# A change to a kernel

A Trainium2 kernel in raw Bass. Each change is traced through the code before it is run; then its result is given, and at the end why.

## The inputs

From the reference program:

~~~python
D_MODEL = 2048
BATCH = 1
SEQ = 256
DEPTH = 1
CTX_LEN = 256
GRID_W = 64
ATTN_HEADS = 8
ATTN_HEAD_DIM = 64
ATTN_VALUE_DIM = 2 * ATTN_HEAD_DIM
ATTN_WIDTH = ATTN_HEADS * ATTN_VALUE_DIM
QK_WIDTH = 2 * ATTN_HEADS * ATTN_HEAD_DIM
ROPE_THETA = 10000.0
Q_BLOCK = 128
POOL_WINDOWS = (2, 4, 8, 16)
POOL_GROUPS = len(POOL_WINDOWS)
POOL_WIDTH = D_MODEL // 2
POOL_GROUP_DIM = POOL_WIDTH // POOL_GROUPS
N_BRANCHES = 2
D_FF = 4 * D_MODEL
EPS = 1e-6
Q_OFF = 0
K_OFF = Q_OFF + QK_WIDTH
V_OFF = K_OFF + QK_WIDTH
P_OFF = V_OFF + ATTN_WIDTH
G_OFF = P_OFF + POOL_WIDTH
IN_WIDTH = G_OFF + N_BRANCHES * D_MODEL
DEPTH_2 = 2
N_MIXERS = 3
HEAD_DIM = 64
ROPE_DIM = HEAD_DIM // 4
ROPE_THETA_2 = 500000.0
NORM_EPS = 1e-5
A_HEADS = D_MODEL // HEAD_DIM
A_KV_HEADS = A_HEADS // 8
A_GROUP = A_HEADS // A_KV_HEADS
A_WIDTH = A_HEADS * HEAD_DIM
A_KV_WIDTH = A_KV_HEADS * HEAD_DIM
A_IN = 2 * A_WIDTH + 2 * A_KV_WIDTH
A_WINDOW = 128
A_QBLOCK = 128
B_HEADS = D_MODEL // HEAD_DIM
def setup_inputs(seed=0):
    out = dict(first_inputs(seed))
    for name, value in second_inputs(seed + 1).items():
        if name != "x":
            out[name + "_2"] = value
    return out
def setup_inputs(seed=0):
    import zlib
    import numpy as np
    out = dict(_drawn_inputs(seed))
    spreads = {}
    factors = {'q_norm_w': 4.414,
     'k_norm_w': 3.638,
     'lambda_q1': 8.0,
     'lambda_q2': 3.935,
     'norm_w_2': 8.0,
     'final_norm_w_2': 2.784,
     'a_sinks_2': 8.0,
     'b_cmp_k_pos_2': 8.0,
     'b_cmp_k_w1_2': 3.632,
     'b_cmp_k_w2_2': 3.637,
     'b_cmp_v_pos_2': 6.603}
    for name, (base, spread) in spreads.items():
        noise = np.random.default_rng([zlib.crc32(name.encode()), seed]).standard_normal(out[name].shape)
        drawn = base * np.exp(spread * noise) if base else spread * noise
        out[name] = __import__('jax').numpy.asarray(drawn.astype(out[name].dtype))
    for name, factor in factors.items():
        out[name] = (out[name] * factor).astype(out[name].dtype)
    return out
~~~

## The kernel

This version passes the check below. Parts that the changes do not touch are left out, as marked.

~~~python
from contextlib import ExitStack
import concourse.bass as bass
import concourse.mybir as mybir
import numpy as np
F32, F32R, I32 = mybir.dt.float32, mybir.dt.float32r, mybir.dt.int32
ACT = mybir.ActivationFunctionType
ALU = mybir.AluOpType
AX = mybir.AxisListType
P = 128
D = 2048
KT = D // P
NW = 512
UK = 4
L = 256
# ... lines 15 to 19 left out
HD = 64
# ... lines 21 to 26 left out
PHASES = [("front", 32, 48), ("att", 32, 8), ("up", 16, 8), ("wo", 16, 4),
          ("mlp", 128, 48), ("a_in", 20, 5), ("a_z", 16, 4), ("a_out", 16, 4), ("b_att", 29, 8), ("b_z", 16, 4),
          ("b_out", 16, 4)]
UNIT, GROUP = {}, {}
UNITS = _g = 0
for _name, _nu, _ng in PHASES:
    UNIT[_name], GROUP[_name] = UNITS, _g
    UNITS, _g = UNITS + _nu, _g + _ng
FRONT = [("u", 0), ("u", 1), ("k", 0), ("k", 1), ("q", 0), ("q", 1), ("v", 0), ("v", 1)]
FRONT_COLS = {"q": 0, "k": W1, "v": 2 * W1, "u": 3 * W1}
# ... lines 37 to 47 stand in the diff
for _u in range(UNITS):
    LOADS += ["plain"] + CONDITIONS_LOADED.get(_u, 0) * ["mod"]
LOAD_OF_UNIT = [n for n, kind in enumerate(LOADS) if kind == "plain"]
LOAD_OF_COND = [n for n, kind in enumerate(LOADS) if kind == "mod"]
BUILDS = [("front", 16), ("mix", 8), ("mlp", 8), ("hidden", 32),
          ("a", 8), ("b", 8)]
BUILD = {}
_b = 0
for _name, _nb in BUILDS:
    BUILD[_name] = _b
    _b += _nb
RMS = {"rows": 0, "att1": 1, "mlp": 25, "a": 26, "b": 27, "final": 28}
# ... lines 60 to 72 left out
def plus(base, step, i):
    return base if i is None else base + step * i
def dit_kernel(nc, a, out):
    ctx = ExitStack()
    sb = lambda n, s, d=F32: ctx.enter_context(nc.sbuf_tensor(n, s, d))
    sem = lambda n: ctx.enter_context(nc.semaphore(n))
    v3 = lambda ap, n: ap.rearrange("p (t n) -> p t n", n=n)
    raw = sb("raw", [P, 4, UK, NW])
    whi = sb("whi", [P, 2, UK, NW], F32R)
    wlo = sb("wlo", [P, 2, UK, NW], F32R)
# ... lines 83 to 86 left out
    qkv = sb("qkv", [P, 10240])
    with nc.sbuf_tensor("front", [P, 8192], F32), nc.sbuf_tensor("ghi", [P, KT, L], F32R) as ghi, \
# ... lines 89 to 101 left out
    sel = sb("sel", [P, P + 2])
# ... lines 103 to 121 left out
    qk6 = v3(qkv[:, 0:6144], W1)
    v1 = v3(qkv[:, 6144:10240], W1)
# ... lines 124 to 128 left out
    cflat = sb("cflat", [P, 2 * KT + 30])
    cvec = cflat[:, 0:2 * KT].rearrange("p (k c) -> p k c", c=2)
# ... lines 131 to 138 left out
    slabT = rows[:, 2304:3072]
    orow, osq = v3(rows[:, 3840:4096], VD), rows[:, 3200:3328]
    modrow2 = rows[:, 3328:3840]
    upa, upb = v3(res[:, 0:1024], NW), v3(res[:, 1024:2048], NW)
    yacc = v3(big[:, 0:4096], D)
    gated_out = v3(qkv[:, 0:1024], NW)
# ... lines 145 to 151 stand in the diff
    causal, windowed = tab[:, 0:384], tab[:, 384:640]
    cmp_mask, cmp_any = tab[:, 640:670], tab[:, 670:672]
    norm, norm_q, norm_half = (silu_c[:, 0, 8 + T * n:8 + T * n + T] for n in range(3))
    sq_part = silu_c[:, 1, 8:16].rearrange("p (t n) -> p t n", t=T)
    mean_o, rstd_o = silu_c[:, 0, 14:15], silu_c[:, 0, 15:16]
    rope_t = [qkv[:, 9472 + 128 * n:9472 + 128 * (n + 1)] for n in range(4)]
    kv_a = v3(qkv[:, 0:1024], NW)
    items = lambda x, n: x.rearrange("p (c u n) -> p c u n", c=2, u=2)[:, :, :, 0:n]
    queries_of = lambda x: x.rearrange("p (g t j n) -> p g t j n", g=KVG, t=T, j=4)
    kT_a, qT_a = qkv[:, 1024:2048], qkv[:, 2048:6144]
    kv6 = v3(qkv[:, 0:3072], 1536)
    qT_b, kTs, kTw = qkv[:, 3072:7168], qkv[:, 7168:8192], qkv[:, 8192:9216]
# ... lines 164 to 168 left out
    ATTN["a"].update(
        qT=queries_of(qT_a), kT=(kT_a, kT_a), gate=qkv[:, 6144:7168], half=4 * [qkv[:, 7168:8192]], norm=qkv[:, 9216:9472],
        norm_w=qkv[:, 7168:7424].rearrange("p (t n) -> p t n", t=T),
        prob=[rows[:, 1040 * n:1040 * (n + 1)] for n in range(2)], probT=(rows[:, 2080:3104], qkv[:, 8192:9216]),
# ... lines 173 to 175 left out
    ATTN["b"].update(
        qT=queries_of(qT_b), kT=(kTs, kTw), gate=qkv[:, 9216:10240], half=half_b, norm=tab[:, 384:640],
# ... lines 178 to 185 left out
    w2c = qkv[:, 9216:9472].rearrange("p (w k n) -> p w k n", w=2, k=2)
    hx, hy, hz = (z2[0:60, 0, 256 * n:256 * (n + 1)] for n in range(3))
    hT, hT_wide = v3(z2[:, 0, 768:888], 60), v3(z2[:, 1, 0:960], 480)
    gT = qkv[:, 9984:10240]
# ... lines 190 to 192 left out
    fin_w, fin_junk = qkv[:, 3072:5120], v3(qkv[:, 5120:9216], D)
    acc = ctx.enter_context(nc.psum_tensor("acc", [P, 4, NW], F32))
    turn = ctx.enter_context(nc.psum_tensor("turn", [P, 2, NW], F32))
    aux = ctx.enter_context(nc.psum_tensor("aux", [P, 2, NW], F32))
    aux_flat = aux[:, :, :].rearrange("p b n -> p (b n)")
    turn_flat = turn[:, :, :].rearrange("p b n -> p (b n)")
    raw_in = [sem(f"raw_in{i}") for i in range(4)]
    hi_ready, lo_ready = sem("hi_ready"), sem("lo_ready")
    units_used, cond_used, shared_done = sem("units_used"), sem("cond_used"), sem("shared_done")
# ... lines 202 to 209 left out
    modcol_ready, modcol_taken = sem("modcol_ready"), sem("modcol_taken")
    modrow_ready, bias_in, c_in, rows_in = sem("modrow_ready"), sem("bias_in"), sem("c_in"), sem("rows_in")
# ... lines 212 to 218 left out
    cond_summed, ones_set = sem("cond_summed"), sem("ones_set")
# ... lines 220 to 242 left out
    def front_done(eng, p):
        (quarter, n) = divmod(p, 12)
        b, rows = FRONT_PRODUCTS[n]
        if FRONT[b][0] in "kv" and rows == 0:
            before = [c for c, r in FRONT_PRODUCTS[:n] if r == 0 and FRONT[c][0] in "kv"]
            eng.wait_ge(shared_done, 4 * quarter + len(before) + 1)
        else:
            eng.wait_ge(units_used, 2 * (8 * quarter + b) + 2)
    def chained(eng, signal):
        count = [0, 0]
        def link(ins, i=None):
            count[0] += 1
            ins.then_inc(signal, 1)
            eng.wait_ge(signal, plus(count[0], count[1], i))
        def looped(per, turns):
            count[1] = per
            start = count[0]
            def end():
                assert count[0] - start == per, (count[0] - start, per)
                count[0], count[1] = start + per * turns, 0
            return end
        return link, looped
    block = ctx.enter_context(nc.Block())
    @block.sync
    def _(sp):
        count = {"load": 0, "plain": 0, "mod": 0}
        def load(kind, src, narrow=False):
            n = count["load"]
            assert LOADS[n] == kind
            count["load"], count[kind] = n + 1, count[kind] + 1
            if n >= 4:
# ... lines 274 to 283 stand in the diff
            c = count["mod"]
# ... lines 285 to 291 stand in the diff
            load("mod", a["w_mod"][k * 512:(k + 1) * 512, c0:c0 + NW])
        def load_unit(src, narrow=False):
            u = count["plain"]
            load("plain", src, narrow)
            for _ in range(CONDITIONS_LOADED.get(u, 0)):
# ... lines 297 to 304 left out
        for _ in range(CONDITIONS_FIRST):
# ... lines 306 to 313 left out
        for j in range(4):
            for k in range(4):
                up = (a["w_b_up"], a["w_a_up"])[k // 2]
                load_unit(up[(k % 2) * 512:(k % 2 + 1) * 512, j * NW:(j + 1) * NW])
# ... lines 318 to 337 left out
        for half in range(2):
            for t, through in enumerate((final_act, final_dve)):
                cols = slice(half * W1, (half + 1) * W1)
                sp.wait_ge(through, half + 1)
                sp.dma_start(out[t * P:(t + 1) * P, cols], rows3[:, t, cols]).then_inc(out_sent, 16)
        sp.wait_ge(out_sent, 64)
    @block.gpsimd
    def _(pool):
# ... lines 346 to 385 left out
        pool.wait_ge(modcol_taken, 1 + CONDITIONS1 + 8)
        pool.memset(ones, 1.0).then_inc(ones_set, 1)
# ... lines 388 to 390 left out
        pool.wait_ge(acc_freed, GROUP["wo"])
# ... lines 392 to 423 left out
    def _(act):
        for signal in (head_sq, exp1):
            act.sem_inc(signal, 1)
        link, looped = chained(act, act_chain)
        def split_halves(first, n, i=None, per=0, loads=0):
            loads = loads or per
            for k, half in ((h // 2, h % 2) for h in range(first, first + n)):
                if k < UNITS:
                    n = LOAD_OF_UNIT[k]
                    if half == 0:
                        act.wait_ge(raw_in[n % 4], plus(16 * (n // 4 + 1), 4 * loads, i))
                    if k >= 2:
                        act.wait_ge(units_used, plus(2 * k - 3 + half, 2 * per, i))
                    on = slice(half * UK // 2, (half + 1) * UK // 2)
                    act.activation(whi[:, k % 2, on], raw[:, n % 4, on], ACT.Copy).then_inc(hi_ready, 1)
        def split(u, n, i=None, per=0, loads=0):
            split_halves(2 * u, 2 * n, i, per, loads)
# ... lines 441 to 444 left out
        def build(g, k, dst, scale=None, shift=None, i=None, per=0):
            bank = turn[:, g % 2, :]
            act.wait_ge(turned, plus(g + 1, per, i))
            out2 = dst[:, k:k + 2, :].rearrange("p k n -> p (k n)")
            if scale is None:
                act.activation(out2, bank, ACT.Copy).then_inc(hi_rounded, 1)
# ... lines 451 to 454 left out
            else:
# ... lines 456 to 461 left out
                act.activation(out2, mtmp[:, g % 2, :], ACT.Copy).then_inc(hi_rounded, 1)
# ... lines 463 to 467 left out
        act.activation(cols1[:, :], aux[:, 0, 0:P], ACT.Copy).then_inc(cols_ready, 1)
# ... lines 469 to 475 left out
        def copy_front_condition(m):
            act.wait_ge(cond_used, 4 * m + 4)
            act.wait_ge(modcol_ready, 1 + m)
            act.activation(modrow1, aux[:, 0, :], ACT.Copy).then_inc(modrow_ready, 1)
        def front_build(n):
# ... lines 481 to 489 left out
            for c in range(2):
                kt = 4 * quarter + 2 * pair + c
# ... lines 492 to 494 left out
            act.activation(dst.rearrange("p k n -> p (k n)"), mtmp[:, n % 2, :], ACT.Copy).then_inc(hi_rounded, 1)
        def take_product(p):
            front_done(act, p)
            act.activation(front_destination(p), banks(p), ACT.Copy).then_inc(acc_freed, 1)
        copy_front_condition(0)
        act.wait_ge(setup_turned, 2)
        act.activation(cols2[:, :], turn[:, 0, 0:V_END], ACT.Copy).then_inc(cols_ready, 1)
# ... lines 502 to 534 left out
        u0, g0 = UNIT["att"], GROUP["att"]
# ... lines 536 to 541 left out
        def copy_head(h):
            act.wait_ge(head_turned, h + 1)
            act.activation(heads[:, h, :], aux[:, 1, 256:512], ACT.Copy, scale=cols2[:, V_SUBLN:V_SUBLN + 1]).then_inc(headT_ready, 1)
        def round_up(g):
            src = dT[:, 2 * g:2 * g + 2, :] if g < 4 else heads[:, 2 * g - 8:2 * g - 6, :]
            act.wait_ge(units_used, 2 * (UNIT["up"] - 4 + 2 * (g // 4) + 1) + 2)
# ... lines 548 to 551 left out
            act.activation(xhi[:, 2 * g:2 * g + 2, :], src, ACT.Copy).then_inc(up_hi, 1)
        for h in range(HEADS1):
            act.wait_ge(slab_turned, 1 + (h + 1))
            act.activation(slabT, aux_flat[:, 0:768], ACT.Copy).then_inc(slabT_ready, 1)
# ... lines 556 to 561 left out
            def copy_probs(t):
                act.wait_ge(attn_turned, plus(t + 1, T, h))
                act.activation(probT, aux[:, 0, :], ACT.Copy).then_inc(attnT_ready, 1)
            def copy_output(t):
                act.wait_ge(head_out, plus(t + 1, T, h))
                act.activation(orow[:, t, :], aux[:, 1, 0:VD], ACT.Copy).then_inc(head_sq, 1)
# ... lines 568 to 584 left out
            act.wait_ge(modcol_ready, 1 + plus(CONDITIONS1, 1, h))
            act.wait_ge(cond_used, plus(COND["att"] + 4, 4, h))
            act.activation(modrow2, acc[:, 2, :], ACT.Copy).then_inc(modrow_ready, 1)
            copy_output(1)
            split(u0 + 5, 1, h, 4, 8)
        for g in range(4, 7):
# ... lines 591 to 600 stand in the diff
        u0 = UNIT["up"]
        for i in range(4):
# ... lines 603 to 611 stand in the diff
            for t in range(T):
                act.activation(junk[:, t, cols], res3[:, t, cols], ACT.Square, accum_out=sq_part[:, t, n:n + 1])\
                   .then_inc(sumsq_ready, 1)
        for n in range(4):
            split(UNIT["wo"] + 4 * n + 2, 1)
            if n == 0:
                build_mix(3)
            split(UNIT["wo"] + 4 * n + 3, 3)
            squares(n, GROUP["wo"] + n, rows3)
        act.wait_ge(rstd_ready, RMS["mlp"] + 1)
        for n in range(4):
            cols = slice(n * NW, (n + 1) * NW)
            act.activation(rows3[:, 0, cols], res3[:, 0, cols], ACT.Copy, scale=rstd[:, 0:1]).then_inc(normed_act, 1)
        for g in range(8):
            build(BUILD["mlp"] + g, 2 * g, xhi, lambda k: scale_x[:, k:k + 1], lambda k: shift_x[:, k:k + 1])
        def quarter(e, u0, b0, loads=16):
# ... lines 628 to 662 left out
        def copy_turned(name):
            act.wait_ge(flat_turned, FLAT[name] + 1)
            act.activation(FLAT_TO[name], turn_flat, ACT.Copy).then_inc(flat_copied, 1)
        def copy_norm(n, at):
            act.wait_ge(norm_turned, n + 1)
            act.activation(at["norm"], aux[:, 1, 0:L], ACT.Copy).then_inc(norm_copied, 1)
        u0 = UNIT["a_in"]
        for g in range(5):
# ... lines 671 to 683 left out
            if g == 0:
                act.wait_ge(norm_ready, 1)
                scaled(kv_a, banks(0), ACT.Copy, norm).then_inc(acc_freed, 1)
            else:
                scaled(q2[:, :, (g - 1) * NW:g * NW], banks(g), ACT.Copy, norm_q).then_inc(acc_freed, 1)
        def attention(name):
# ... lines 690 to 707 left out
            def copy_probs(q):
# ... lines 709 to 712 left out
                act.activation(at["probT"][q % 2][:, 0:2 * keys], turn[:, 0, 0:2 * keys], ACT.Copy).then_inc(probsT_ready[0], 1)
            def gate_tanhs(g):
                act.wait_ge(acc_freed, GROUP[at["z"]] + g + 1)
                act.wait_ge(taken, r0 + 2 * g)
                act.activation(at["gate"], at["half"][g], ACT.Tanh).then_inc(gate_tanh, 1)
            def outputs(n):
                g, t = divmod(n, T)
                act.wait_ge(taken, r0 + n + 1)
                act.activation(ghi[:, 4 * g:4 * g + 4, t * P:(t + 1) * P], v3(at["o"][n], P), ACT.Copy).then_inc(o_hi, 1)
# ... lines 722 to 747 left out
        u0, g0 = UNIT["b_att"], GROUP["b_att"]
        for n in range(4):
# ... lines 750 to 760 left out
            if n < 3:
                scaled(kv6[:, :, n * NW:(n + 1) * NW], banks(g0 + n), ACT.Copy, norm).then_inc(acc_freed, 1)
            else:
                act.activation(gT, banks(g0 + 3)[:, 0, 0:L], ACT.Copy).then_inc(gT_ready, 1)
        def step(kind, n):
# ... lines 766 to 769 left out
            elif kind == "hidden":
                act.wait_ge(hid_ready, n + 1)
                act.activation(hx, aux[0:60, 0, 0:256], ACT.Copy).then_inc(gelu_x, 1)
                act.wait_ge(gelu_arg, n + 1)
                act.activation(hy, hy, ACT.Tanh, scale=0.7978845608028654).then_inc(gelu_tanh, 1)
            elif kind == "turn_hidden":
                act.wait_ge(hT_turned, n + 1)
                if n == 0:
                    act.activation(hT, v3(aux[:, 1, 0:120], 60), ACT.Copy).then_inc(hT_ready, 1)
# ... lines 779 to 784 left out
            elif kind == "out":
# ... lines 786 to 791 left out
                else:
                    act.activation(v_all, aux[0:HG * NC, 0, 0:256], ACT.Copy).then_inc(cmp_stored, 1)
        for u in range(16):
# ... lines 795 to 800 left out
            if u % 4 == 3:
                group_done(u0 + 13 + u)
                scaled(q2[:, :, u // 4 * NW:(u // 4 + 1) * NW], banks(g0 + u // 4), ACT.Copy, norm_q).then_inc(acc_freed, 1)
# ... lines 804 to 811 left out
        for half in range(2):
            part = rows3[:, 0, half * W1:(half + 1) * W1]
            act.activation(part, part, ACT.Copy, scale=rstd[:, 0:1]).then_inc(final_act, 1)
    @block.vector
    def _(dve):
        dve.sem_inc(modcol_taken, 1)
        link, looped = chained(dve, dve_chain)
        bc = lambda ap, shape: ap.to_broadcast(shape)
        def split_halves(first, n, i=None, per=0):
            for k, half in ((h // 2, h % 2) for h in range(first, first + n)):
                if k < UNITS:
                    on = slice(half * UK // 2, (half + 1) * UK // 2)
                    dve.wait_ge(hi_ready, plus(2 * k + 1 + half, 2 * per, i))
                    dve.tensor_tensor(wlo[:, k % 2, on], raw[:, LOAD_OF_UNIT[k] % 4, on], whi[:, k % 2, on].bitcast(F32), ALU.subtract)\
                       .then_inc(lo_ready, 1)
        def split(u, n, i=None, per=0):
            split_halves(2 * u, 2 * n, i, per)
# ... lines 829 to 832 left out
        def build(g, k, hi, lo, scale=None, shift=False, i=None, per=0):
            dve.wait_ge(hi_rounded, plus(g + 1, per, i))
            bank = turn[:, g % 2, :]
# ... lines 836 to 838 left out
            elif scale is None:
                dve.tensor_tensor(flat(lo), bank, flat(hi).bitcast(F32), ALU.subtract).then_inc(xt_ready, 1)
# ... lines 841 to 845 left out
        def left_operand_of_conditions():
            sc = silu_c[:, :, :].rearrange("p c k -> p k c")
            dve.memset(cflat[:, 2 * KT:], 0.0).then_inc(modw_ready, 1)
            dve.tensor_copy(cvec, sc).then_inc(modw_ready, 1)
        def mean_of_blocks(sums, eps):
            dve.wait_ge(sumsq_ready, sums)
            link(dve.tensor_reduce(mean[:, 0:T], sq_part, AX.X, ALU.add))
            dve.tensor_scalar(mean[:, 0:T], mean[:, 0:T], 1.0 / D, eps, ALU.mult, ALU.add).then_inc(mean_ready, 1)
# ... lines 854 to 856 left out
        dve.tensor_scalar(mean[:, 0:4], lam[:, 4:8], 1.0 / D, EPS1, ALU.mult, ALU.add).then_inc(mean_ready, 1)
# ... lines 858 to 862 left out
        def take_front_condition(m):
            quarter, shift = divmod(m, 2)
            at = (0 if shift else 32) + 8 * quarter
            dve.wait_ge(modcol_ready, 1 + m + 1)
            dve.tensor_copy(modcol[:, at:at + 8], aux[:, 1, 0:8]).then_inc(modcol_taken, 1)
            if shift:
                k0, k1 = 4 * quarter, 4 * quarter + 4
                dve.wait_ge(modcol_taken, 1 + m + 1)
# ... lines 871 to 883 left out
        def add_product(p):
# ... lines 885 to 887 left out
            dve.tensor_tensor(dst, banks(p), dst, ALU.add).then_inc(acc_freed, 1)
        def tables():
# ... lines 890 to 914 left out
            dve.tensor_scalar(angk, angk, -1.0, float(np.float32(np.pi / 2)), ALU.mult, ALU.add).then_inc(sin_arg, 1)
        halves = lambda x: x.rearrange("p s (c f two d) -> p s c f two d", c=2, f=2, two=2)
        pairs_of = lambda x: x.rearrange("p s (c d) -> p s c d", c=2)
        def mean_squares(h, i):
# ... lines 919 to 921 left out
            dve.tensor_scalar(mean[:, 0:12], mean[:, 0:12], 1.0 / HD, EPS1, ALU.mult, ALU.add).then_inc(mean_ready, 1)
        def prepare(h, i, root):
# ... lines 924 to 934 left out
            dve.tensor_tensor(slab, slab, slab2, ALU.add).then_inc(slab_ready, 1)
# ... lines 936 to 968 left out
        u0 = UNIT["att"]
# ... lines 970 to 973 left out
        def head(h, i, last=False):
# ... lines 975 to 983 left out
            def output(t):
                root = RMS["att1"] + (2 if last else 3) + t
                dve.wait_ge(head_sq, 1 + (plus(t + 1, T, h)))
                link(dve.tensor_tensor_reduce(out=osq, in0=orow[:, t, :], in1=orow[:, t, :], scale=1.0, scalar=0.0, op0=ALU.mult,
                                              op1=ALU.add, accum_out=mean_o), i)
                dve.tensor_scalar(mean_o, mean_o, 1.0 / VD, EPS1, ALU.mult, ALU.add).then_inc(mean_ready, 1)
# ... lines 990 to 1012 left out
            dve.wait_ge(modcol_ready, 1 + plus(CONDITIONS1 + 1, 1, h))
            dve.tensor_copy(modcol[:, bass.ds(h * 8, 8)], acc[:, 3, 0:8]).then_inc(modcol_taken, 1)
# ... lines 1015 to 1021 left out
        dve.wait_ge(modcol_taken, 1 + CONDITIONS1 + 8)
        link(dve.tensor_tensor(scale_x[:, :], mc[:, 0, 16:32], cols1[:, 64:80], ALU.add))
        link(dve.scalar_tensor_tensor(scale_x[:, :], scale_x[:, :], 1.0, cols2[:, V_NORM2:V_NORM2 + KT], ALU.add, ALU.mult))
        dve.tensor_tensor(shift_x[:, :], mc[:, 0, 0:16], cols1[:, 48:64], ALU.add).then_inc(cond_ready, 1)
        low_up(7)
        def add_condition(b):
            if b == 0:
                dve.wait_ge(bias_in, 32)
            dve.wait_ge(modcol_ready, 1 + CONDITIONS1 + 8 + b + 1)
            part = (ga_b, gm_b)[b // 4][:, (b % 4) * NW:(b % 4 + 1) * NW]
            dve.tensor_tensor(part, aux[:, 1 if b < 4 else b % 2, :], part, ALU.add).then_inc(modcol_taken, 1)
# ... lines 1033 to 1038 stand in the diff
            ga = (slice(D + i * NW, D + (i + 1) * NW), slice(i * NW, (i + 1) * NW))
            def gated_sum(n, dst):
# ... lines 1041 to 1066 stand in the diff
            dve.tensor_tensor(res3[:, :, cols], res3[:, :, cols], gated_out, ALU.add).then_inc(acc_freed, 1)
            if n < 3:
                split_halves(2 * (u0 + 5) + 1, 1)
        mean_of_blocks(4 + 4 * T, EPS1)
        dve.wait_ge(rstd_ready, RMS["mlp"] + 1)
        for n in range(4):
            cols = slice(n * NW, (n + 1) * NW)
            dve.tensor_scalar(rows3[:, 1, cols], res3[:, 1, cols], rstd[:, 1:2], None, ALU.mult).then_inc(normed, 1)
        split(UNIT["mlp"] + 1, 1)
        for g in range(8):
            build(BUILD["mlp"] + g, 2 * g, xhi, xlo, shift=True)
# ... lines 1078 to 1112 stand in the diff
            split(u0 + 9, 1, e, 16)
# ... lines 1114 to 1126 stand in the diff
                split(u0 + 11 + 2 * n, 1, e, 16)
                group_done(u0 + 9 + 2 * n, e, 16)
                cols = slice(n * NW, (n + 1) * NW)
                part = yacc[:, :, cols]
# ... lines 1131 to 1138 stand in the diff
                    link(dve.tensor_tensor(part, part, bc(gm_b[:, cols].unsqueeze(1), [P, T, NW]), ALU.mult))
                    dve.tensor_tensor(res3[:, :, cols], res3[:, :, cols], part, ALU.add).then_inc(res_done, 1)
        def norms(n, root):
            dve.wait_ge(sumsq_ready, 4 + 4 * T + T * n)
            dve.tensor_scalar(mean[:, 0:T], lam[:, 6:8], 1.0 / D, EPS2, ALU.mult, ALU.add).then_inc(mean_ready, 1)
            dve.wait_ge(rstd_ready, root + 1)
# ... lines 1145 to 1147 left out
        with dve.Fori(0, 4) as e:
            end = looped(12, 4)
            quarter(e, UNIT["mlp"], GROUP["mlp"], BUILD["hidden"], 0, conditions=True)
            end()
        with dve.Fori(0, 3) as e:
            quarter(e, UNIT["mlp"] + 4 * 16, GROUP["mlp"] + 4 * 6, BUILD["hidden"] + 4 * 4, 8)
        quarter(None, UNIT["mlp"] + 7 * 16, GROUP["mlp"] + 7 * 6, BUILD["hidden"] + 7 * 4, 14, last=True)
# ... lines 1155 to 1159 left out
        def rotate(x, n_heads, i=None):
# ... lines 1161 to 1168 left out
            ins = dve.tensor_tensor(x2, tmp[2], tmp[3], ALU.add)
# ... lines 1170 to 1190 left out
        def attention(name):
# ... lines 1192 to 1199 left out
                dve.tensor_tensor(v3(at["half"][g], L), acc[:, 2:4, :].rearrange("p b (c n) -> p (b c) n", c=2),
                                  bc(at["norm"].unsqueeze(1), [P, 4, L]), ALU.mult).then_inc(acc_freed, 1)
# ... lines 1202 to 1220 left out
            def weigh(q):
# ... lines 1222 to 1224 left out
                total = s8[:, q % 2, 0:4]
# ... lines 1226 to 1232 left out
                dve.tensor_tensor(x, x, bc(total.unsqueeze(2), [P, 4, keys]), ALU.mult).then_inc(weighed, 1)
# ... lines 1234 to 1239 left out
            def outputs(n):
# ... lines 1241 to 1246 left out
                dve.tensor_tensor(v3(at["o"][n], P), v3(aux[:, n % 2, :], P), gate3[:, :, t * P:(t + 1) * P], ALU.mult)                   .then_inc(taken, 1)
            def outputs_low(n):
                g, t = divmod(n, T)
                tiles, tok = slice(4 * g, 4 * g + 4), slice(t * P, (t + 1) * P)
                dve.wait_ge(o_hi, r0 + n + 1)
                dve.tensor_tensor(glo[:, tiles, tok], v3(at["o"][n], P), ghi[:, tiles, tok].bitcast(F32), ALU.subtract)                   .then_inc(gated, 1)
            heads_cmp = lambda x: x.rearrange("p (h n) -> p h n", h=HG)
            def compressed_maxima(n):
# ... lines 1255 to 1257 left out
                if n >= 1:
                    dve.tensor_copy(cmp_pT, aux[0:HG * NC, n % 2, P:2 * P]).then_inc(cmp_pT_ready, 1)
# ... lines 1260 to 1274 left out
            for q in range(ns + 4):
# ... lines 1276 to 1290 left out
                elif name == "b" and q == ns:
                    dve.wait_ge(cmp_scored, ROUNDS + 1)
                    dve.tensor_copy(cmp_pT, aux[0:HG * NC, 0, P:2 * P]).then_inc(cmp_pT_ready, 1)
# ... lines 1294 to 1303 left out
        def add_output(name, n):
            part = res3[:, :, n * NW:(n + 1) * NW]
            dve.tensor_tensor(part, banks(GROUP[name] + n), part, ALU.add).then_inc(acc_freed, 1)
# ... lines 1307 to 1379 left out
        for half in range(2):
# ... lines 1381 to 1383 left out
    def _(pe):
        for signal, n in ((modcol_ready, 1), (slab_turned, 1)):
            pe.sem_inc(signal, n)
        def multiply(u, k, k_units, bank0, k_first=0, hi=xhi, lo=xlo, i=None, per=0, tiles=range(UK), used=True, tile=lambda kt: kt):
            for kk in tiles:
                if kk % 2 == 0:
                    pe.wait_ge(lo_ready, plus(2 * u + 1 + kk // 2, 2 * per, i))
                kt = k_first + UK * k + kk
                w_hi, w_lo = whi[:, u % 2, kk], wlo[:, u % 2, kk]
                for t in range(T):
                    bank = acc[:, bank0 + t, :]
# ... lines 1395 to 1402 left out
        def product(u0, g, k_units, k_first=0, hi=xhi, lo=xlo, built=None, i=None, per=0, g_count=0, g_per=0):
# ... lines 1404 to 1409 left out
        def condition(c, k, bank, i=None, per=0, loads=0):
            n = LOAD_OF_COND[c]
            pe.wait_ge(raw_in[n % 4], plus(16 * (n // 4 + 1), 4 * loads, i))
            for kk in range(UK):
                kt = UK * k + kk
                mm = pe.matmul(bank[32 * kk:32 * (kk + 1), :], cflat[:, 2 * kt:2 * kt + 32], raw[:, n % 4, kk],
                               start=k == 0, stop=k == 3, tile_position=(0, 32 * kk))
            mm.then_inc(cond_used, 1)
        def front_condition(c):
            if c % 4 == 0:
                pe.wait_ge(modrow_ready, c // 4)
            condition(COND["front"] + c, c % 4, aux[:, 0, :])
        def front_columns(m):
            pe.wait_ge(modrow_ready, m + 1)
            pe.wait_ge(modcol_taken, 1 + m)
            for s in range(4):
                mm = pe.matmul(aux[:, 1, 2 * s:2 * s + 2], modrow1[:, s * P:(s + 1) * P], sel[:, P:P + 2], start=True, stop=True)
            mm.then_inc(modcol_ready, 1)
        def front_rows(n):
# ... lines 1429 to 1431 left out
            for k in range(2):
                for t in range(T):
                    kt = 4 * quarter + 2 * pair + k
# ... lines 1435 to 1470 left out
        pe.transpose(aux[:, 0, 0:P], vec1, ident[:, :]).then_inc(setup_turned, 1)
# ... lines 1472 to 1522 left out
        u0, g0 = UNIT["att"], GROUP["att"]
# ... lines 1524 to 1530 left out
        def pool_product(g):
            if g == 0:
                pe.wait_ge(pool_in, 32)
            pe.wait_ge(modcol_taken, 1 + CONDITIONS1 + g)
# ... lines 1535 to 1539 left out
        for h in range(HEADS1):
# ... lines 1541 to 1551 left out
            def turn_probs(t):
                pe.wait_ge(attn1, plus(t + 1, T, h))
                for k in range(4):
                    mm = pe.transpose(aux[:, 0, k * P:(k + 1) * P], prob[:, 0, k * P:(k + 1) * P], ident[:, :])
                mm.then_inc(attn_turned, 1)
            def output(t):
# ... lines 1558 to 1561 left out
                for k in range(4):
                    mm = pe.matmul(aux[:, 1, 0:VD], probT[:, k * P:(k + 1) * P], v1[:, k, h * VD:(h + 1) * VD],
# ... lines 1564 to 1585 left out
            pe.wait_ge(modrow_ready, plus(CONDITIONS1 + 1, 1, h))
            pe.wait_ge(modcol_taken, 1 + plus(CONDITIONS1, 1, h))
            if h < 4:
                pe.wait_ge(y_ready, h + 1)
            for s in range(4):
                mm = pe.matmul(acc[:, 3, 2 * s:2 * s + 2], modrow2[:, s * P:(s + 1) * P], sel[:, P:P + 2],
                               start=True, stop=True)
# ... lines 1593 to 1606 stand in the diff
        for i in range(4):
            for k in range(4):
                if k % 2 == 0:
                    pe.wait_ge(acc_freed, g0 + 2 * i + k // 2 - 1)
# ... lines 1611 to 1623 stand in the diff
            for k in range(4):
                if n == 0:
                    built("mix")(k)
# ... lines 1627 to 1645 stand in the diff
                          ready=lambda g: pe.wait_ge(squared, plus(s0 + g // 2 + 1, 2, e)))
            if first:
                first_group("mlp", "mlp", rows3, ready=normed_rows)
            else:
                product(u0, 0, 4, built=built("mlp"), i=e, per=16, g_count=g0, g_per=6)
            pe.wait_ge(acc_freed, plus(g0, 6, e))
            for k in range(4):
                multiply(u0 + 4 + k, k, 4, 2, i=e, per=16)
                if last and k in (0, 3):
                    for b in (4, 5) if k == 0 else (6, 7):
                        sum_rows(b)
# ... lines 1657 to 1660 left out
            for tiles in ((0, 1, 2), (3,)):
                multiply(u0 + 8, 0, 2, 0, 0, hhi, hlo, e, 16, tiles=tiles)
                if tiles[0] == 0:
# ... lines 1664 to 1692 left out
        u0, g0 = UNIT["a_in"], GROUP["a_in"]
# ... lines 1694 to 1706 left out
        def multiply_gate(u, k, tiles):
            for kk in tiles:
                if kk % 2 == 0:
                    pe.wait_ge(lo_ready, 2 * u + 1 + kk // 2)
                kt = UK * k + kk
                for c in range(4):
                    bank = acc[:, 2 + c // 2, c % 2 * L:(c % 2 + 1) * L]
# ... lines 1714 to 1721 left out
        def multiply_out(name, i, tiles=range(UK)):
            n, k = OUT_ORDER[i]
            multiply(UNIT[name] + i, k, 4, 2 * ((GROUP[name] + n) % 2), 0, ghi, glo, tiles=tiles)
        def attention(name):
# ... lines 1726 to 1728 left out
            def fill(half):
                u, part = divmod(half, 2)
                tiles = (0, 1) if part == 0 else (2, 3)
# ... lines 1732 to 1788 left out
            def compressed(n):
                bank = aux[:, (n + 1) % 2, :]
# ... lines 1791 to 1854 left out
        u0, g1 = UNIT["b_att"], GROUP["b_att"]
# ... lines 1856 to 1867 left out
        for kt in range(KT):
            if kt % 8 == 0:
                pe.wait_ge(lo_ready, 2 * u + 1 + kt // 8)
# ... lines 1871 to 1927 left out
def shape_constants():
    f = np.float32
    sel = np.zeros((P, P + 2), f)
# ... lines 1931 to 1940 left out
    half = HD // 2
# ... lines 1942 to 1947 left out
        for tiles in (slice(0, 2), slice(2, 4)):
# ... lines 1949 to 1991 left out
~~~

## The check

Each version is built for the chip and then run in the instruction-level simulator with its race detector on. The run must end, and the outputs must be finite and agree with the reference within bounds. A version can fail by a data race, a semaphore race, a deadlock, NaN or inf, wrong values, a read of memory that it has not written, or a refusal by the build. The simulator fills memory that was never written with NaN and refuses most reads of bytes that still belong to an earlier tile. The race detector takes semaphore waits and drains, with what follows from them, as order. Queue order serves between TensorE's matmuls and transposes, except in the row-tile case below; on another engine it does not order a compute instruction's write after an earlier compute instruction's read, whatever the distance. It also counts as data races, when nothing orders them, two engines on one PSUM bank and 32-partition quadrant, reads included; two matmuls from different row tiles of one tiling mode into one bank and quadrant; and two Pool instructions in which different Q7 cores both read or both write the same 16 partitions, the cores being counted from each operand's start partition. A wait on an engine's compute instruction covers its earlier compute instructions. Most reads of SBUF or PSUM bytes last written under another tensor's name are refused, padding included.

## Change 1, to the kernel above

~~~diff
--- before.py
+++ after.py
@@ -37,11 +37,14 @@
 FRONT_CONDITIONS = (1, 1, 2, 2, 2, 0, 0, 0)
 FRONT_PRODUCTS = [(b, rows) for b, (name, _) in enumerate(FRONT) for rows in range(2 if name in "kv" else 1)]
 CONDITIONS1 = 8
-COND = {"front": 0, "att": 32, "up": 64, "mlp": 80}
+COND = {"front": 0, "att": 32, "sums": 64, "mlp": 80}
 CONDITIONS_FIRST = 8
-CONDITIONS_AT = [n for _ in range(3) for n in FRONT_CONDITIONS] + 8 * [0] + 48 * [1]
-CONDITIONS_MLP = (4, 8, 10, 12)
+CONDITIONS_AT = [n for _ in range(3) for n in FRONT_CONDITIONS] + 8 * [0] + 32 * [1]
+CONDITIONS_UP, CONDITIONS_WO, CONDITIONS_MLP = (1, 3, 5, 7, 9, 11, 13, 15), (1, 2, 3, 5, 6, 7, 9, 10), (4, 6, 11, 13)
 CONDITIONS_LOADED = {u + 2: n for u, n in enumerate(CONDITIONS_AT)}
+for _name, _at in (("up", CONDITIONS_UP), ("wo", CONDITIONS_WO)):
+    for _i in _at:
+        CONDITIONS_LOADED[UNIT[_name] + _i] = CONDITIONS_LOADED.get(UNIT[_name] + _i, 0) + 1
 for _e in range(4):
     CONDITIONS_LOADED.update({UNIT["mlp"] + 16 * _e + _i: 1 for _i in CONDITIONS_MLP})
 LOADS = CONDITIONS_FIRST * ["mod"]
@@ -145,7 +148,7 @@
     cond_sum, ones = qkv[:, 4096:6144], qkv[:, 8704:8832]
     mix_tile = lambda kt: 2 * (kt // 4) + kt % 2 + 8 * (kt % 4 // 2)
     ga_b, gm_b = qkv[:, 4096:6144], qkv[:, 6144:8192]
-    modrow3 = qkv[:, 8192:8704]
+    gate_sum = (qkv[:, 8192:8704], qkv[:, 8832:9344])
     hid = v3(rows[:, 0:2048], W1)
     q2, z2 = v3(big[:, 0:4096], D), v3(big[:, 4096:8192], D)
     kdup = z2[:, 0, 1024:2048].rearrange("p (t g n) -> p t g n", t=T, g=KVG)
@@ -274,10 +277,10 @@
                 before = LOADS[0:n - 3]
                 if before[-1] == "plain":
                     sp.wait_ge(lo_ready, 2 * before.count("plain"))
-                elif before.count("mod") <= COND["mlp"]:
+                elif before.count("mod") <= COND["sums"]:
                     sp.wait_ge(cond_used, before.count("mod"))
                 else:
-                    sp.wait_ge(cond_summed, before.count("mod") - COND["mlp"])
+                    sp.wait_ge(cond_summed, before.count("mod") - COND["sums"])
             to = raw[:, n % 4].rearrange("p k (c n) -> p (k c) n", n=P) if narrow else raw[:, n % 4]
             sp.dma_start(to, src.rearrange("(k p) n -> p k n", p=P)).then_inc(raw_in[n % 4], 16)
         def load_condition():
@@ -285,7 +288,7 @@
             k, b = c % 4, c // 4
             if c < COND["att"]:
                 c0 = (0 if b % 2 else D) + b // 2 * NW
-            elif c < COND["up"]:
+            elif c < COND["sums"]:
                 c0 = 3 * D + (b - 8) * NW
             else:
                 c0 = (2 * D, 5 * D)[(b - 16) // 4] + b % 4 * NW
@@ -591,10 +594,6 @@
             round_up(g)
         copy_head(7)
         round_up(7)
-        def copy_condition(b):
-            act.wait_ge(cond_used, COND["up"] + 4 * b + 4)
-            act.wait_ge(modcol_ready, 1 + CONDITIONS1 + 8 + b)
-            act.activation(modrow3, aux[:, 0, :], ACT.Copy).then_inc(modrow_ready, 1)
         def build_mix(i):
             for g in (2 * i, 2 * i + 1):
                 build(BUILD["mix"] + g, mix_tile(2 * g), ghi, lambda k: 0.5)
@@ -603,9 +602,7 @@
             split(u0 + 4 * i + 2, 2)
             if i:
                 build_mix(i - 1)
-            split(u0 + 4 * i + 4, 1)
-            copy_condition(i)
-            split(u0 + 4 * i + 5, 1)
+            split(u0 + 4 * i + 4, 2)
         def squares(n, group, junk):
             act.wait_ge(acc_freed, group + 1)
             cols = slice(n * NW, (n + 1) * NW)
@@ -1033,6 +1030,26 @@
         def build_mix(i):
             for g in (2 * i, 2 * i + 1):
                 build(BUILD["mix"] + g, mix_tile(2 * g), ghi, glo, lambda k: 0.5)
+        def sum_rows(total, c, k, tiles, i=None):
+            n = LOAD_OF_COND[c]
+            if tiles[0] == 0:
+                dve.wait_ge(raw_in[n % 4], plus(16 * (n // 4 + 1), 80, i))
+            for kk in tiles:
+                kt = UK * k + kk
+                x = cflat[:, 2 * kt:2 * kt + 1]
+                if kt == 0:
+                    ins = dve.tensor_scalar(total, raw[:, n % 4, kk], x, None, ALU.mult)
+                else:
+                    ins = dve.scalar_tensor_tensor(total, raw[:, n % 4, kk], x, total, ALU.mult, ALU.add)
+                if kk < UK - 1:
+                    link(ins, i)
+            if tiles[-1] == UK - 1:
+                ins.then_inc(cond_summed, 1)
+                dve.wait_ge(cond_summed, plus(c - COND["sums"] + 1, 4, i))
+        def split_and_sum(u, c):
+            for half in range(2):
+                split_halves(2 * u + half, 1)
+                sum_rows(gate_sum[c // 4 % 2], COND["sums"] + c, c % 4, (2 * half, 2 * half + 1))
         for i in range(4):
             u0 = UNIT["up"] + 4 * i
             cols = slice(i * NW, (i + 1) * NW)
@@ -1041,26 +1058,36 @@
                 for t in range(T):
                     ins = dve.scalar_tensor_tensor(dst[:, t, :], gates[:, t, ga[n]], 1.0, acc[:, 2 * n + t, :], ALU.add, ALU.mult)
                 return ins
-            split(u0 + 2, 2)
+            split_and_sum(u0 + 2, 2 * i)
+            split(u0 + 3, 1)
             gated_sum(0, upa).then_inc(acc_freed, 1)
             if i > 0:
-                add_condition(i - 1)
                 build_mix(i - 1)
-            split(u0 + 4, 1)
+            split_and_sum(u0 + 4, 2 * i + 1)
             group_done(u0 + 3)
             link(gated_sum(1, upb))
             dve.tensor_tensor(rows3[:, :, cols], upa, upb, ALU.add).then_inc(acc_freed, 1)
             split(u0 + 5, 1)
         dve.wait_ge(x_in, 16)
+        SUMMED_WITH = {2: 8, 3: 9, 4: 10, 6: 11, 7: 12, 8: 13, 10: 14, 11: 15}
         for n in range(4):
             u0 = UNIT["wo"] + 4 * n
-            split_halves(2 * (u0 + 2), 2)
+            def block(i):
+                if i in SUMMED_WITH:
+                    split_and_sum(UNIT["wo"] + i, SUMMED_WITH[i])
+                else:
+                    split(UNIT["wo"] + i, 1)
+            block(4 * n + 2)
             if n == 0:
                 build_mix(3)
-            split_halves(2 * (u0 + 3), 5 if n < 3 else 4)
-            if n == 0:
-                add_condition(3)
-            dve.wait_ge(modcol_taken, 1 + CONDITIONS1 + 12)
+            block(4 * n + 3)
+            if n < 3:
+                block(4 * n + 4)
+                split_halves(2 * (u0 + 5), 1)
+            else:
+                split_halves(2 * (u0 + 4), 2)
+            add_condition(n)
+            dve.wait_ge(modcol_taken, 1 + CONDITIONS1 + 8 + n + 1)
             group_done(u0 + 3)
             cols = slice(n * NW, (n + 1) * NW)
             link(dve.tensor_tensor(gated_out, banks(n), bc(ga_b[:, cols].unsqueeze(1), [P, T, NW]), ALU.mult))
@@ -1078,35 +1105,25 @@
         norm_a = lambda k: cols2[:, V_NORM_A + k:V_NORM_A + k + 1]
         norm_b = lambda k: cols2[:, V_NORM_B + k:V_NORM_B + k + 1]
         def quarter(e, u0, g0, b0, s0, last=False, conditions=False):
-            def sum_condition(k):
-                n = LOAD_OF_COND[COND["mlp"] + k]
-                total = cond_sum[:, bass.ds(e * NW, NW)]
-                dve.wait_ge(raw_in[n % 4], plus(16 * (n // 4 + 1), 80, e))
-                for kk in range(UK):
-                    kt = UK * k + kk
-                    c = cflat[:, 2 * kt:2 * kt + 1]
-                    if kt == 0:
-                        ins = dve.tensor_scalar(total, raw[:, n % 4, kk], c, None, ALU.mult)
-                    else:
-                        ins = dve.scalar_tensor_tensor(total, raw[:, n % 4, kk], c, total, ALU.mult, ALU.add)
-                    if kk < UK - 1:
-                        link(ins, e)
-                ins.then_inc(cond_summed, 1)
-                dve.wait_ge(cond_summed, plus(k + 1, 4, e))
+            def split_with_condition(u, k):
+                for half in range(2):
+                    split_halves(2 * u + half, 1, e, 16)
+                    if conditions:
+                        sum_rows(cond_sum[:, bass.ds(e * NW, NW)], COND["mlp"] + k, k, (2 * half, 2 * half + 1), e)
             def square(n):
                 dve.wait_ge(acc_freed, plus(g0 + n + 1, 6, e))
                 part = hid[:, :, n * NW:(n + 1) * NW]
                 dve.tensor_tensor(part, part, part, ALU.mult).then_inc(squared, 1)
             def hidden(g):
                 build(b0 + g, 2 * g, hhi, hlo, i=e, per=4)
-            split(u0 + 2, 4, e, 16)
+            split(u0 + 2, 3, e, 16)
+            split_with_condition(u0 + 5, 0)
             square(0)
-            if conditions:
-                sum_condition(0)
             if last:
                 add_condition(4)
                 add_condition(5)
-            split(u0 + 6, 2, e, 16)
+            split(u0 + 6, 1, e, 16)
+            split_with_condition(u0 + 7, 1)
             hidden(0)
             split(u0 + 8, 1, e, 16)
             hidden(1)
@@ -1114,13 +1131,14 @@
             square(1)
             hidden(2)
             hidden(3)
-            if conditions:
-                sum_condition(1)
             if last:
                 add_condition(6)
                 add_condition(7)
             for n in range(4):
-                split(u0 + 10 + 2 * n, 1, e, 16)
+                if n in (1, 2):
+                    split_with_condition(u0 + 10 + 2 * n, n + 1)
+                else:
+                    split(u0 + 10 + 2 * n, 1, e, 16)
                 if last and n:
                     for g in (2 * n - 2, 2 * n - 1):
                         build(BUILD["a"] + g, 2 * g, xhi, xlo, norm_a)
@@ -1131,8 +1149,6 @@
                 if n == 0:
                     dve.wait_ge(zeroed, 1)
                 dve.tensor_tensor(part, banks(n), part, ALU.add).then_inc(acc_freed, 1)
-                if conditions and n < 2:
-                    sum_condition(2 + n)
                 if last:
                     dve.wait_ge(modcol_taken, 1 + CONDITIONS1 + 16)
                     dve.wait_ge(acc_freed, g0 + 2 + n + 1)
@@ -1593,14 +1609,13 @@
             mm.then_inc(modcol_ready, 1)
         pe.wait_ge(acc_freed, GROUP["up"])
         u0, g0 = UNIT["up"], GROUP["up"]
-        def condition_of_sum(b, k):
-            if k == 0:
-                pe.wait_ge(modrow_ready, CONDITIONS1 + 8 + b)
-            condition(COND["up"] + 4 * b + k, k, aux[:, 0, :])
-        def spread_condition(b):
-            pe.wait_ge(modrow_ready, CONDITIONS1 + 8 + b + 1)
+        def sum_rows(b):
+            if b == 0:
+                pe.wait_ge(ones_set, 1)
+            pe.wait_ge(cond_summed, 4 * b + 4 if b < 4 else 32)
             pe.wait_ge(modcol_taken, 1 + CONDITIONS1 + 8 + b)
-            pe.matmul(aux[:, 1, :], sel[:, 0:P], modrow3, start=True, stop=True).then_inc(modcol_ready, 1)
+            total, bank = (gate_sum[b % 2], 1) if b < 4 else (cond_sum[:, (b - 4) * NW:(b - 3) * NW], b % 2)
+            pe.matmul(aux[:, bank, :], ones, total, start=True, stop=True).then_inc(modcol_ready, 1)
         def turn_mix(i):
             pe.wait_ge(acc_freed, GROUP["up"] + 2 * i + 2)
             turn_rows("mix", rows3, (2 * i, 2 * i + 1))
@@ -1611,13 +1626,12 @@
                 if i == 0:
                     pe.wait_ge(up_ready, 2 * k + 2)
                 multiply(u0 + 4 * i + k, k % 2, 2, 2 * (k // 2), 8 * (k // 2))
-                if i > 0 and k == 0:
-                    spread_condition(i - 1)
                 if i > 0 and k == 1:
                     turn_mix(i - 1)
                 if i == 0 and k == 0:
                     turn_head(HEADS1 - 1)
-                condition_of_sum(i, k)
+                if (i, k) == (3, 0):
+                    sum_rows(0)
         u0, g0 = UNIT["wo"], GROUP["wo"]
         for n in range(4):
             pe.wait_ge(acc_freed, g0 + n - 1)
@@ -1627,19 +1641,13 @@
                 multiply(u0 + 4 * n + k, k, 4, 2 * ((g0 + n) % 2), 0, ghi, glo, tile=mix_tile)
                 if n == 0 and k == 0:
                     turn_mix(3)
-                if k == 0 and n == 0:
-                    spread_condition(3)
+                if k == 3 and n == 0 or k == 1 and n > 1:
+                    sum_rows(max(n, 1))
         pe.wait_ge(cond_ready, 5)
         def normed_rows(g):
             pe.wait_ge(normed_act, g // 2 + 1)
             pe.wait_ge(normed, 4 + g // 2 + 1)
         u0, g0 = UNIT["mlp"], GROUP["mlp"]
-        def sum_rows(b):
-            if b == 4:
-                pe.wait_ge(ones_set, 1)
-                pe.wait_ge(cond_summed, 16)
-            pe.wait_ge(modcol_taken, 1 + CONDITIONS1 + 8 + b - 1)
-            pe.matmul(aux[:, b % 2, :], ones, cond_sum[:, (b - 4) * NW:(b - 3) * NW], start=True, stop=True).then_inc(modcol_ready, 1)
         def quarter(e, u0, g0, b0, s0, first=False, last=False):
             def hidden(pairs):
                 turn_rows(b0, hid, pairs, i=e, per=4,
~~~

### Trace

1. Hunks in order.
- Tables: `COND["sums"]` is 64; conditions 64..79 move to `CONDITIONS_UP` and `CONDITIONS_WO`; the MLP positions become (4, 6, 11, 13).
- `gate_sum` replaces `modrow3`: qkv columns 8192:8704 and 8832:9344.
- SP: the `cond_used`/`cond_summed` boundary moves from 80 to 64; the address bound only takes the new name.
- ACT: `copy_condition` goes, with its `cond_used` and `modcol_ready` waits and its `modrow_ready` increments.
- DVE up and wo: `sum_rows` and `split_and_sum`; `add_condition(n)` moves into wo.
- DVE MLP: `split_with_condition` interleaves sums with half splits.
- PE: `condition_of_sum` and `spread_condition` go; one `sum_rows(b)` serves b = 0..7 on aux banks, `modcol_taken` and `modcol_ready`.

2. Load counts. `CONDITIONS_AT` has 24 + 8 + 32 = 64 entries and carries 24 + 32 = 56 conditions; with 8 first, 64 = `COND["sums"]`. Up adds 8 and wo adds 8, so 80 precede the MLP, as `COND["mlp"]` says. Unit 64 is load 126, condition 62 load 127, unit 65 load 128, condition 63 load 129, condition 64 load 130. The attention loop's `split(u0 + 5, 1, h, 4, 8)` at h = 7 needs load 72 + 56 = 128 for unit 65, which agrees.

3. Can the loads stall in the four raw slots? Condition 64 (load 130) is summed with unit 66 (load 131), before load 134 needs the slot. Condition 72 (load 154) is summed with unit 82 (load 155); condition 74 (158) with unit 84 (159); condition 79 (170) with unit 91 (171). In the first MLP quarter condition 80 is load 181, summed with unit 101 (load 182); load 185 follows that. Condition 83 is load 193, summed with unit 110 (194). Twenty loads per quarter keep slots fixed, and 5 per slot times 16 gives the 80 in `plus(..., 80, i)`. No stall here.

4. Sum chain. Three of four steps go through `link`, so each read of `total` follows a wait; the fourth is followed by `cond_summed`. Four conditions times three links match `looped(12, 4)`. For c = 80 + k the awaited count is 17 + k + 4e, matching 16 earlier sums. The operands are fp32 SBUF tiles and a `[P, 1]` scalar, legal on VectorE. `total` is first written by the `kt == 0` multiply, before PE's `cond_summed` wait of 4b + 4.

5. Could `gate_sum[0]` be rewritten (local condition 8, unit 82) while PE still reads it for b = 0? `split_halves` of unit 82 waits on `hi_ready`, and ACT's split waits `units_used >= 161`, the first half of unit 80. PE issued `sum_rows(0)` at `(i, k) == (3, 0)`, earlier, and the Trainium skill on TensorE states that matmuls complete in program order. Ordered. For `gate_sum[1]`, local condition 12 at unit 87 follows `units_used >= 171`, inside unit 85, after `sum_rows(1)` behind unit 83. Ordered too.

6. Wo order on PE and DVE. `sum_rows(1)` stands after unit 83 and waits `modcol_taken >= 18`. That is `add_condition(0)`, which DVE reaches after half a split of unit 85; that half needs only `units_used >= 167`, the first half of unit 83. `add_condition(0)` waits `modcol_ready >= 18`, given by `sum_rows(0)`. For b = 2 and 3, PE issues after k == 1 of n = 2 and 3, needing 19 and 20, left by the previous trips. The wo phase advances and ends with `modcol_taken` at 17 + 4 = 21. Aux bank 1's last earlier reader, `copy_head(7)`, precedes `round_up(7)`, and PE's `up_ready` waits stand before `sum_rows(0)`.

7. The last MLP quarter, first pair. After `multiply(u0 + 4, ...)` PE runs `sum_rows(4)` and `sum_rows(5)`. The wait changed from `... + 8 + b - 1` to `... + 8 + b`: now 21 and 22. For b = 5, 22 is `add_condition(4)`. DVE reaches it after the split of u0+5 and `square(0)`, which needs `acc_freed` for the group ending at u0+3. ACT's order there is left out, so this pair is not settled, but nothing printed blocks it.

8. The second pair. After `multiply(u0 + 7, ...)`, the k = 3 branch `for b in (4, 5) if k == 0 else (6, 7): sum_rows(b)` runs. `sum_rows(6)` waits 23, `add_condition(5)`: done. `sum_rows(7)` waits `1 + 8 + 8 + 7` = 24. Counting `modcol_taken`: 1 initial, 8 front, 8 attention, then conditions 0..5 give 23. The 24th is `add_condition(6)` on DVE. Before the change this wait asked for 23, with b = 6 and 7 in different banks and no need for condition 6.

9. What stands before `add_condition(6)` on DVE? The printed order is `square(1)`, `hidden(2)`, `hidden(3)`, then `if last: add_condition(6)`. `hidden(2)` is `build(b0 + 2, ...)`, whose first line is `dve.wait_ge(hi_rounded, plus(g + 1, per, i))`. ACT supplies that increment only after `act.wait_ge(turned, plus(g + 1, per, i))`, and `turned` for this build comes from PE's `turn_rows(b0, hid, pairs, ...)`.

10. Could PE have turned pair 2 before `sum_rows(7)`? Pair 2 covers hidden tiles 4 and 5, columns 512:768 of `hid`, the second hidden group. `ready=lambda g: pe.wait_ge(squared, plus(s0 + g // 2 + 1, 2, e))` asks for s0 + 2 at g = 2, given by `square(1)`. `square(1)` waits `acc_freed` of g0 + 1, and that group consists of units u0+4..u0+7. PE must therefore finish `multiply(u0 + 7)` first, and the next instructions in its queue are `sum_rows(6)` and `sum_rows(7)`. The pair-2 turn lies behind `sum_rows(7)` wherever the omitted lines put it.

11. The cycle closes: PE at `sum_rows(7)` waits for DVE's `add_condition(6)`; DVE at `hidden(2)` waits for ACT's rounding; ACT waits for PE's turn, queued after `sum_rows(7)`. The Trainium skill's overview states that each engine has its own instruction stream and synchronizes through semaphores, so a wait in PE's stream holds the later turn back.

12. Weighing. The load slots, the double-buffered sums and the wo phase close. The first pair in the last quarter rests partly on omitted ACT lines, but the second pair forms a cycle on every schedule, from printed lines. No earlier race was found. The forecast is that the run stops in the last MLP quarter with PE, DVE and ACT waiting on each other.

Verdict before the run: it deadlocks (chance of passing: 4 in 100).

### Result

The version deadlocked.

~~~text
DeadlockException: Deadlock detected!
simulate(): machine quiescent with 22 timeline(s) still parked — deadlock:
  core 0 I-12446: parked on SemWait { wait: SyncWait { sync_type: semaphore, id: 126, ant_name: Some("modcol_taken"), wait_mode: sem_ge_imm, wait_value: Some(24), wait_reg: None }, receive_overhead_ns: 29 }
  core 0 I-2478: parked on SemWait { wait: SyncWait { sync_type: semaphore, id: 110, ant_name: Some("turned"), wait_mode: sem_ge_imm, wait_value: Some(63), wait_reg: None }, receive_overhead_ns: 8 }
  core 0 I-5350: parked on SemWait { wait: SyncWait { sync_type: semaphore, id: 111, ant_name: Some("hi_rounded"), wait_mode: sem_ge_imm, wait_value: Some(63), wait_reg: None }, receive_overhead_ns: 7 }
[cut]
~~~

## Trying a fix

Steps 8 to 11 found it: I-12446 is `sum_rows(7)` at `modcol_taken` 24; 63 on `turned` and `hi_rounded` is `hidden(2)`, build 32 + 28 + 2. From b = 4 banks alternate, so `b - 1` suffices, also for b = 5; b < 4 keeps `b`. The message is cut.

~~~diff
--- before.py
+++ after.py
@@ -1614,5 +1614,5 @@
                 pe.wait_ge(ones_set, 1)
             pe.wait_ge(cond_summed, 4 * b + 4 if b < 4 else 32)
-            pe.wait_ge(modcol_taken, 1 + CONDITIONS1 + 8 + b)
+            pe.wait_ge(modcol_taken, 1 + CONDITIONS1 + 8 + (b if b < 4 else b - 1))
             total, bank = (gate_sum[b % 2], 1) if b < 4 else (cond_sum[:, (b - 4) * NW:(b - 3) * NW], b % 2)
             pe.matmul(aux[:, bank, :], ones, total, start=True, stop=True).then_inc(modcol_ready, 1)
~~~

`sum_rows(7)` now asks for 23, which `add_condition(5)` gives before `hidden(2)`, so PE reaches the turn of pair 2. Bank safety holds: b = 5, 6 and 7 ask for 21, 22 and 23, the takings of conditions 3, 4 and 5, the last readers of their banks; b = 4 writes bank 0, which conditions 0 to 3 do not use. A race in the left-out lines that the deadlock hid remains possible, but the printed orders close. Chance of passing: 88 in 100.

The patched version passed the check.

The run confirms the patch: the last quarter passes `sum_rows(7)`, and the races that the deadlock could have hidden did not appear in the check. The patched version was not run on a chip. It cures the fault and gives up nothing of the change, since conditions 4 to 7 regain their earlier offset. For b = 4 the wait for 20 is more than bank 0 needs, as before the change.

## Why change 1 failed

A wait cannot end when an increment that it still needs depends on work queued behind it on the same engine. Before the change `8 + b - 1` protected conditions 4 to 7: it held conditions 5 to 7 each only for the last reader of its own bank, one condition further back than on a shared bank. A chip would hang too (not run): the Trainium skill on hangs names unsatisfiable semaphore waits as a cause.

The trace in hindsight. The forecast was right, by the real cause; steps 8 to 11 decided it. The recounts agree: load 126 for unit 64, load 130 for condition 64, load 171 for unit 91, and `modcol_taken` 21 after wo.

The result settles step 7's doubt: TensorE stopped at the wait of the second pair, so the first pair, waiting for 21 and 22, went through. Step 10 leaned on the left-out body of `turn_rows`, and the parked wait on `turned` agrees with it. Step 6 used `up_ready` increments whose lines are left out; the patched version shows no fault there.

To carry over. When two helpers with different offsets in a semaphore wait are merged into one, recount the wait for every index of each caller, and check that the increment it asks for does not depend on work queued behind the wait on the same engine.
